# A change to a kernel

A Trainium2 kernel in raw Bass. Each change is traced through the code before it is run; then its result is given, and at the end why.

## The inputs

From the reference program:

~~~python
D_MODEL = 1024
BATCH = 1
SEQ = 256
DEPTH = 1
HG_HEADS = 4
HG_DK = 128
HG_DV = 128
HG_KEY_WIDTH = HG_HEADS * HG_DK
HG_WIDTH = HG_HEADS * HG_DV
HG_CHUNK = 64
MB_HEADS = 8
MB_DH = 64
MB_WIDTH = MB_HEADS * MB_DH
MB_BLOCK = 256
MB_TOPK = 3
MB_QCHUNK = 16
REL_BUCKETS = 32
REL_MAX_DIST = 128
N_GROUPS = 4
EXPERTS_PER_GROUP = 8
N_EXPERTS = N_GROUPS * EXPERTS_PER_GROUP
TOP_K = 2
EXPERT_HIDDEN = 512
MOE_BLOCK = 128
DN_ALPHA = (2.0 * DEPTH) ** 0.25
DN_BETA = (8.0 * DEPTH) ** -0.25
NORM_EPS = 1e-5
IN_SIZES = (HG_KEY_WIDTH, HG_KEY_WIDTH, HG_WIDTH, HG_WIDTH, MB_WIDTH, MB_WIDTH, MB_WIDTH, D_MODEL, D_MODEL)
IN_COLS = sum(IN_SIZES)
DEPTH_2 = 2
FOX_HEADS = 8
FOX_HEAD_DIM = 64
DIFF_HEADS = 4
DIFF_HEAD_DIM = 64
DIFF_V_DIM = 2 * DIFF_HEAD_DIM
FOX_WIDTH = FOX_HEADS * FOX_HEAD_DIM
DIFF_WIDTH = DIFF_HEADS * DIFF_V_DIM
MIX_WIDTH = FOX_WIDTH + DIFF_WIDTH
D_FF = 2816
Q_BLOCK = 128
ROPE_THETA = 10000.0
FFN_RES_WEIGHT = 0.5
IN_COLS_2 = int(sum(IN_SPLITS))
def setup_inputs(seed=0):
    out = dict(first_inputs(seed))
    for name, value in second_inputs(seed + 1).items():
        if name != "x":
            out[name + "_2"] = value
    return out
def setup_inputs(seed=0):
    import zlib
    import numpy as np
    out = dict(_drawn_inputs(seed))
    spreads = {}
    factors = {'lb_logits': 3.875,
     'hg_norm_g': 2.798,
     'rel_bias': 3.114,
     'b_group': 4.058,
     'b_expert': 4.35,
     'ffn1_norm_2': 4.287,
     'lambda_q1_2': 4.528,
     'diff_subln_2': 17.005,
     'ffn2_norm_2': 5.815,
     'final_norm_2': 7.493,
     'mix_norm_2': 2.973,
     'lambda_q2_2': 3.714,
     'lambda_k2_2': 3.305}
    for name, (base, spread) in spreads.items():
        noise = np.random.default_rng([zlib.crc32(name.encode()), seed]).standard_normal(out[name].shape)
        drawn = base * np.exp(spread * noise) if base else spread * noise
        out[name] = __import__('jax').numpy.asarray(drawn.astype(out[name].dtype))
    for name, factor in factors.items():
        out[name] = (out[name] * factor).astype(out[name].dtype)
    return out
~~~

## The kernel

This version passes the check below. Parts that the changes do not touch are left out, as marked.

~~~python
import math
from contextlib import ExitStack
import numpy as np
import concourse.bass as bass
from concourse import mybir
F32 = mybir.dt.float32
F32R = mybir.dt.float32r
I32 = mybir.dt.int32
ALU = mybir.AluOpType
ACT = mybir.ActivationFunctionType
AX = mybir.AxisListType
P = 128
T = 256
TT = T // P
D = 1024
KB = D // P
# ... lines 17 to 19 left out
MB_HEADS = 8
DH = 64
BUCKETS = 32
# ... lines 23 to 25 left out
EXPERTS = GROUPS * PER_GROUP
ROUTED = GROUPS + EXPERTS
TOP_K = 2
# ... lines 29 to 34 left out
PER_SLOT = 24
SLOT = PER_SLOT * P
RING = 8
PLACES = (6, 7, 0, 1, 5)
# ... lines 39 to 41 left out
VCOLS = 256
V_SLOTS = 4
T_BLOCKS = 36
# ... lines 45 to 50 stand in the diff
WITH_FORGET = MIX_ORDER.index("v2")
FORGET_BANKS = (6, 7)
HEADS_AT = ("d0", "d1", "d2", "d3", "f0", "f1", "f2", "f3")
# ... lines 54 to 63 left out
WINDOWS = T // WIN
GROUP = P // WIN
ASSIGNED = T * TOP_K
# ... lines 67 to 69 left out
LOCAL = T
SEEN = (slice(0, P), slice(P, 3 * P))
# ... lines 72 to 80 left out
    at, out = 0, {}
# ... lines 82 to 93 left out
def kind_count(u, kind):
    return sum(what == kind for what, _ in projection_units()[:u + 1])
# ... lines 96 to 98 left out
    n = i // 3
    return n if n < V_FIRST else n + V_SLOTS
def quarter_at(n):
# ... lines 102 to 114 stand in the diff
FIRST_SPLIT = FIRST_SLOTS + 2 * (THIRDS - 1)
FIRST_H = KB + PAIRS + 2 + KB
class Chain:
# ... lines 118 to 133 left out
def program(nc, x_in, first_w, moe_w, layer_w, consts_in, late_in, iota_in, params_in, rows_in, b_v_in, out):
    ctx = ExitStack()
    with ctx:
        def sb(name, shape, dt=F32):
            return ctx.enter_context(nc.sbuf_tensor(name, shape, dt))
        def overlaid(name, shape, before, parts, after):
            with nc.sbuf_tensor(name, shape, F32) as first:
                pass
            if before:
                sb(f"{name}_before", [P, before])
            later = [sb(part, [P, *s], F32R) for part, s in parts.items()]
            if after:
                sb(f"{name}_after", [P, after])
            return first, *later
        sems = {}
        def S(name):
            if name not in sems:
                sems[name] = ctx.enter_context(nc.semaphore(name))
            return sems[name]
# ... lines 153 to 160 left out
        ring, lo_first, w_hi, lo_last = overlaid("ring", [P, RING, SLOT], 0, {
            "lo_first": (2, SLOT), "w_hi": (HI_BUFS, SLOT), "lo_last": (3, SLOT)}, 0)
        x_t = sb("x_t", [P, KB, T])
        h_t = sb("h_t", [P, KB, T])
        sq = sb("sq", [P, KB, T])
        stat = sb("stat", [P, 4, T])
        vtok, hid_vtok = overlaid("vtok", [P, TT, D], 0, {"hid_vtok": (4, 2, T)}, 0)
        probs, hid_probs = overlaid("probs", [P, 4, TT, T], 0, {"hid_probs": (4, 2, T)}, 0)
        probs_t, hid_probs_t = overlaid("probs_t", [P, 2, TT, T], 0, {"hid_probs_t": (2, 2, T)}, 0)
        small = sb("small", [P, 4, 4, TT])
        meta = sb("meta", [1, 2 * EXPERTS], I32)
# ... lines 172 to 178 left out
        ffs = sb("ffs", [P, 6, TT, 8])
        band = sb("band", [P, 8, SUB])
        decays = sb("decays", [P, 2, 4 * NSUB])
# ... lines 182 to 191 stand in the diff
            at, got = 0, {}
            for name, shape in sizes.items():
                n = math.prod(shape)
                v = area[:, at:at + n]
                if len(shape) > 1:
                    names = "abcd"[:len(shape)]
                    v = v.rearrange(f"p ({' '.join(names)}) -> p {' '.join(names)}", **dict(zip(names, shape)))
                got[name] = v
# ... lines 200 to 208 stand in the diff
        band_p = h_t[:, :, :].rearrange("p (r h) t -> p r h t", r=2)
        attended = sq[:, 4:8, :]
        band_rows = stat[:, 0, :]
        hg_scores = h_t[:, 0:6, :].rearrange("p n t -> p (n t)").rearrange("p (h n t) -> p h n t", h=4, n=3)
        wide = h_t[:, :, :].rearrange("p n (d t) -> p n d t", d=SUB)
        bias_row = probs_t[0:8, 0, :, :].rearrange("p a t -> p (a t)")
        AREA_SLOTS = EXPERT_SLOTS * SLOT
        iota, picked = area[:, AREA_SLOTS:AREA_SLOTS + WINDOWS * P], area[:, AREA_SLOTS + WINDOWS * P:AREA_SLOTS + 10 * P]\
# ... lines 217 to 233 left out
        forget_masks = (h_t[:, 0:6, :].rearrange("p n t -> p (n t)").rearrange("p (h k) -> p h k", k=3 * P),
                        area[:, AREA - 6 * T:AREA].rearrange("p (h k) -> p h k", k=3 * P))
# ... lines 236 to 238 left out
        scratch = nc.dram_tensor("bias_rows_dram", [8, 2 * T], F32, kind="Internal").ap()
        forget_rows = nc.dram_tensor("forget_rows_dram", [8, T], F32, kind="Internal").ap()
# ... lines 241 to 258 stand in the diff
            place = PLACES[n % FIRST_RAW]
            return lo_first[:, place, :] if place < 2 else lo_last[:, place - 5, :]
        def first_hi(n):
            return w_hi[:, n % HI_BUFS, :]
        def first_split(n, third=THIRDS - 1):
            return THIRDS * n + third + 1 if n < 2 else n + 1 + 2 * (THIRDS - 1)
# ... lines 265 to 337 left out
                a_part_used(eng, q)
        def parts_of(at, c):
# ... lines 340 to 350 stand in the diff
                return hid_probs[:, c - 14, :, :]
            if c < 20:
                return hid_probs_t[:, c - 18, :, :]
            return hid_own[:, c - 20, :, :]
# ... lines 355 to 367 left out
        def a_part(q):
            n = q % LAYER_SLOTS
            odd = has_b(q) and (n if n < MIX_AT else n - FFN2_AT) % 2
            return slice(0, KB * P if odd else PART_A * P if has_b(q) else slot_width(q))
        def b_part(q):
            return slice(a_part(q).stop, SLOT)
        EXPERT_SLOT_USED = ("expert_slot0_used", "expert_slot1_used", "expert_slot2_used", "down_done")
# ... lines 375 to 386 stand in the diff
        seen = probs[:, :, :, :].rearrange("p u j t -> p u (j t)")[:, :, 0:3 * P]
        seen_t = probs_t[:, :, :, :].rearrange("p u j t -> p u (j t)")[:, :, 0:3 * P]
# ... lines 389 to 396 stand in the diff
            for n in range(FIRST_SLOTS):
                if n == 0:
                    for i, landed in enumerate(third_landed):
                        cols = slice(THIRD * i, THIRD * (i + 1))
                        sp.dma_start(first_raw(0)[:, cols], first_w[0][:, cols]).then_inc(landed, 16)
                    sp.dma_start(params[:], params_in).then_inc(S("params_loaded"), 16)
                    continue
                if n == 2:
                    sp.dma_start(rows[:], rows_in).then_inc(S("tables_loaded"), 16)
                    sp.dma_start(consts[:], consts_in).then_inc(S("tables_loaded"), 16)
# ... lines 407 to 439 stand in the diff
            settled(sp)
            for q in range(LAYERS * LAYER_SLOTS):
                at = q % len(PLACES)
                if q == len(PLACES) - 1:
                    sp.wait_ge(S("moe_done"), 1)
                elif q >= len(PLACES):
                    slot_consumed(sp, q - len(PLACES))
                cols = slice(0, slot_width(q))
                sp.dma_start(ring[:, PLACES[at], cols], layer_w[q][:, cols]).then_inc(layer_full[at], 16)
                layer, n = divmod(q - len(PLACES), LAYER_SLOTS)
                for i in PARTNERS_AFTER.get(n - MIX_AT, ()):
                    pair = slice(2 * i, 2 * i + 2)
                    sp.wait_ge(S("qk_read"), PAIRED * layer + i + 1)
                    for b in range(P // 32):
                        to, of = slice(32 * b, 32 * b + 32), slice(32 * (b ^ 1), 32 * (b ^ 1) + 32)
                        sp.dma_start(partner[to, pair, :], qk[of, pair, :]).then_inc(partner_landed[i % 2], 16)
                if layer >= 0 and n - MIX_AT == SPREAD_AFTER:
                    sp.wait_ge(S("ncum_ready"), layer + 1)
                    sp.dma_start(forget_rows, ncum[0:8, :]).then_inc(S("ncum_stored"), 16)
                    sp.wait_ge(S("ncum_stored"), 16 * (layer + 1))
                    sp.wait_ge(S("rope_done"), 4 * (layer + 1))
                    for i in range(2):
                        src = bass.AP(tensor=forget_rows.tensor, offset=4 * i * T, ap=[[0, P], [T, 4], [1, T]])
                        sp.dma_start(forget_masks[i][:, :, P:3 * P], src).then_inc(S(f"forget_landed{i}"), 16)
            for p in range(PAIRS):
                pair = slice(2 * p, 2 * p + 2)
                sp.wait_ge(S("h_made"), p + 1)
                sp.dma_start(out[:, pair, :], h_t[:, pair, :]).then_inc(S("stored"), 16)
            sp.wait_ge(S("stored"), 16 * PAIRS)
        @block.gpsimd
        def _(pool):
            own = Chain(pool, S("pool_own"))
            pool.memset(h_t[:], 0.0).then_inc(S("band_p_zero"), 1)
# ... lines 473 to 480 left out
            src = bass.AP(tensor=copies.tensor, offset=P - 1, ap=[[rows_of - 1, P], [2 * T, MB_HEADS], [1, LOCAL]])
            pool.dma_start(bias, src).then_inc(S("bias_moved"), 16)
# ... lines 483 to 490 left out
            def normalised(layer, n):
                pool.wait_ge(S("pair_recip_ready"), 8 * layer + n + 1)
                first = 2 * (n % 2)
# ... lines 494 to 509 left out
            def scaled(layer, f):
                for c in range(CHUNKS):
                    n = CHUNKS * (2 * layer + f) + c
                    pool.wait_ge(S("gate_scaled"), n + 1)
                    up = gate_pair[:, n % 2, 1, :]
# ... lines 515 to 528 left out
            for p in range(PAIRS):
                pair = slice(2 * p, 2 * p + 2)
# ... lines 531 to 548 left out
        def _(pe):
            def half(bank, i, parts=P):
# ... lines 551 to 557 left out
            def second_norm_sums():
                for p in range(PAIRS):
                    pe.wait_ge(S("x_updates"), PAIRS + p + 1)
                    for k in (2 * p, 2 * p + 1):
                        last = pe.matmul(half(0, 0), ones, x_t[:, k, :], start=k == 0, stop=k == KB - 1)
# ... lines 563 to 569 left out
                for i in range(2):
                    pe.wait_ge(S("folded"), 3 + i)
                    for k in (4 + 2 * i, 5 + 2 * i):
                        for j in range(TT):
                            last = pe.matmul(ps[1][:, j:j + 1], h_t[:, k, j * P:(j + 1) * P], ones[:, 0:1],
# ... lines 575 to 810 left out
            for j in range(2, KB):
# ... lines 812 to 815 left out
                for k in range(KB):
                    last = out_block(j, k)
                if j % 2:
                    last.then_inc(S("wide_done"), 1)
                elif j == 6:
                    last.then_inc(S("slot_used"), 1)
# ... lines 822 to 829 left out
            pe.matmul(half(0, 0), ones, x_t[:, KB - 1, :], start=False, stop=True).then_inc(S("sum_ready"), 1)
# ... lines 831 to 855 left out
            for j in range(TT):
                for k in range(KB):
                    last = pe.transpose(ps[4 + 2 * j + k // 4][:, k % 4 * P:(k % 4 + 1) * P],
                                        h_t[:, k, j * P:(j + 1) * P], ident)
            last.then_inc(S("x_tok_done"), 1)
# ... lines 861 to 878 left out
            def combine(start, told=None):
                for side in range(2):
                    for g in range(GROUP):
                        rows_of = slice(WIN * g, WIN * (g + 1))
                        m = pe.matmul(half(4 + g, side), y[rows_of, side, :], share_t[rows_of, :],
# ... lines 884 to 893 stand in the diff
            pe.wait_ge(S("combine_zero"), 1)
# ... lines 895 to 905 stand in the diff
                    settled(pe)
                    for j in range(TT):
                        for g in range(GROUP):
                            m = pe.matmul(ps[2][WIN * g:WIN * (g + 1), 0:T], pick[:, j, :],
                                          x_tok[:, j, T * g:T * (g + 1)], start=j == 0, stop=j == TT - 1)
                    m.then_inc(S("picked_done"), 1)
                    pe.wait_ge(S("picked_ready"), before + w + 1)
                    settled(pe)
                    for side in range(2):
                        m = pe.transpose(ps[1][:, P * (1 + side):P * (2 + side)], picked[:, side, :], ident)
                    m.then_inc(S("picked_turned"), 1)
# ... lines 917 to 923 stand in the diff
                                          start=k == 0, stop=k == KB - 1)
                        if k == 2:
                            m.then_inc(S("expert_slot0_used"), 1)
                        elif k == 5:
                            m.then_inc(S("expert_slot1_used"), 1)
                    m.then_inc(S("up_done"), 1)
                    pe.wait_ge(S("y_ready"), before + w + 1)
# ... lines 931 to 935 left out
                    pe.wait_ge(S("hid_ready"), before + w + 1)
                    settled(pe)
                    pe.transpose(ps[1][:, 0:P], two["hid"], ident).then_inc(S("hid_turned"), 1)
# ... lines 939 to 945 stand in the diff
                                          start=k == 0, stop=k == 3)
                        if k == 0:
                            m.then_inc(S("expert_slot2_used"), 1)
                    m.then_inc(S("down_done"), 1)
            with pe.Fori(0, ROUNDS) as turn:
# ... lines 951 to 957 stand in the diff
            def norm_sum(value):
                pe.wait_ge(S("sq_summed"), value - 1)
                pe.matmul(half(norm_bank(value), 0), ones, sq[:, 0, :], start=True, stop=True).then_inc(S("sum_ready"), 1)
# ... lines 961 to 975 left out
            def swiglu(layer, f):
# ... lines 977 to 1010 left out
                def down(j):
# ... lines 1012 to 1030 left out
            def mixer(layer):
# ... lines 1032 to 1038 left out
                def project(u):
# ... lines 1040 to 1046 left out
                    for part, k in sorted(order, key=lambda n: n[1]) if u == 0 else order:
# ... lines 1048 to 1051 left out
                        first = part == k == 0 if u == 0 else k == 0
# ... lines 1053 to 1095 left out
                def turn(n):
# ... lines 1097 to 1201 left out
        def _(act):
# ... lines 1203 to 1206 left out
            def squares(waited, value):
                for p in range(PAIRS):
                    act.wait_ge(S(waited), PAIRS * (value - 1) + p + 1)
                    settled(act)
                    pair = slice(2 * p, 2 * p + 2)
# ... lines 1212 to 1227 left out
            def split_hi(n):
# ... lines 1229 to 1231 left out
                if n < 2:
                    for i in range(THIRDS):
                        if n == 0:
                            act.wait_ge(third_landed[i], 16)
                        cols = slice(THIRD * i, THIRD * (i + 1))
                        act.copy(first_hi(n)[:, cols], first_raw(n)[:, cols]).then_inc(S("hi_a_ready"), 1)
                    return
                cols = slice(0, first_width(n))
                act.copy(first_hi(n)[:, cols], first_raw(n)[:, cols]).then_inc(S("hi_a_ready"), 1)
            act.wait_ge(S("x_loaded"), 16)
            for k in range(KB):
                act.copy(wide_hi(k), x_t[:, k, :]).then_inc(S("h_hi_ready"), 1)
# ... lines 1244 to 1247 left out
            def copy_band():
                act.wait_ge(S("band_done"), SUB)
                act.copy(band_rows, ps[4][:, 0:T]).then_inc(S("band_rows_ready"), 1)
            def copy_levels():
                act.wait_ge(S("level_done"), 4)
                act.wait_ge(S("intra_ready"), 1)
                for m in range(3):
                    n = SUB << m
                    src = ps[(2, 3, 6)[m]][:, :].rearrange("p (h j c l) -> p h j c l", h=4, j=TT, l=n)
# ... lines 1257 to 1267 left out
            def evacuate(u):
# ... lines 1269 to 1274 left out
                for side in range(2):
                    b = BLOCK_ORDER[i + side]
                    src, by = ps[bank][:, side * T:(side + 1) * T], param("b_in", b)
# ... lines 1278 to 1289 left out
                    else:
                        if b == 32:
                            act.wait_ge(S("level_ready"), 1)
                        m = act.activation(gate_rows(b - 20), src, ACT.Sigmoid, bias=by)
                m.then_inc(S("proj_read"), 1)
            def attended_hi(n):
                act.wait_ge(S("score_done"), PAIRS)
                act.wait_ge(S("o_copied"), n + 1)
                act.copy(ab_hi(4 + n), attended[:, n, :]).then_inc(S("h_hi_ready"), 1)
# ... lines 1299 to 1305 stand in the diff
            split_hi(1)
            split_hi(2)
# ... lines 1308 to 1371 left out
            for k in range(4):
                act.activation(h_t[:, k, :], x_t[:, k, :], ACT.Copy, scale=param("ln1_g", k)).then_inc(S("router_in"), 1)
# ... lines 1374 to 1381 left out
            act.copy(stat[:, 1, :], ps[1][:, T:2 * T]).then_inc(S("router_in"), 1)
# ... lines 1383 to 1392 left out
            with act.Fori(0, EXPERTS) as e:
                packed = act.value_load(meta[0:1, bass.ds(e, 1)], min_val=1,
                                        max_val=16 * (EXPERTS + ASSIGNED // WIN) + WINDOWS)
                before, passes = packed // 16, packed % 16
                with act.Fori(0, passes) as w:
                    act.wait_ge(S("picked_done"), before + w + 1)
                    settled(act)
                    act.copy(picked, ps[2][:, 0:T].rearrange("p (s n) -> p s n", s=2)).then_inc(S("picked_ready"), 1)
                    act.wait_ge(S("up_done"), before + w + 1)
                    settled(act)
                    act.activation(two["sg"], ps[0][:, 0:P], ACT.Silu).then_inc(S("moe_silu"), 1)
                    act.wait_ge(S("share_turned"), before + w + 1)
                    settled(act)
                    act.copy(share_t, ps[2][:, T:2 * T]).then_inc(S("share_t_ready"), 1)
                    act.wait_ge(S("down_done"), before + w + 1)
                    settled(act)
                    act.copy(y, ps[3][:, 0:T].rearrange("p (s n) -> p s n", s=2)).then_inc(S("y_ready"), 1)
            act.copy(lbs[:, 0:1], lbs[:, 4:5]).then_inc(S("moe_done"), 1)
# ... lines 1411 to 1417 stand in the diff
                act.copy(hi_of(q)[:, cols], ring[:, PLACES[q % len(PLACES)], cols]).then_inc(S("hi_a_ready"), 1)
            def hi_b(q):
                if has_b(q) and q < LAYERS * LAYER_SLOTS:
                    cols = b_part(q)
                    act.copy(hi_of(q)[:, cols], ring[:, PLACES[q % len(PLACES)], cols]).then_inc(S("hi_b_ready"), 1)
            def hi_parts(at, c):
                for q, part in parts_of(at, c):
# ... lines 1425 to 1428 left out
            def square(p):
                pair = slice(2 * p, 2 * p + 2)
                act.activation(sq[:, pair, :], x_t[:, pair, :], ACT.Square).then_inc(S("sq_ready"), 1)
            def pair_hi(value, p):
                act.wait_ge(S("x_updates"), PAIRS * (1 + value) + p + 1)
                for k in (2 * p, 2 * p + 1):
                    act.activation(h_hi[:, k, :], x_t[:, k, :], ACT.Copy, scale=norm_gain(value, k))\
                        .then_inc(S("h_hi_ready"), 1)
# ... lines 1437 to 1506 left out
            def second_norm_made(p):
                act.wait_ge(S("scaled"), 4 + KB + p + 1)
                for k in (2 * p, 2 * p + 1):
                    m = act.activation(x_t[:, k, :], x_t[:, k, :], ACT.Identity, scale=param("ln2_g", k),
                                       bias=param("ln2_b", k))
                m.then_inc(S("x_updates"), 1)
            def mixer(layer):
                at = LAYER_SLOTS * layer + MIX_AT
                value = 3 * layer + 2
                def evacuate(u):
# ... lines 1517 to 1519 left out
                    for j in range(TT):
                        src = ps[FORGET_BANKS[j]][:, 0:VCOLS] if u == WITH_FORGET else \
# ... lines 1522 to 1544 left out
                def diff_root(i):
                    pair = h_t[:, 2 * i:2 * i + 2, :]
# ... lines 1547 to 1625 left out
        def _(dve):
# ... lines 1627 to 1783 left out
            def residual_scaled(p):
                pair = x_t[:, 2 * p:2 * p + 2, :]
# ... lines 1786 to 1858 left out
            def next_level(m):
                n = SUB << (m - 1)
                total = decays[:, (m - 1) % 2, 0:4 * T // n].rearrange("p (b two) -> p b two", two=2)
                dve.wait_ge(S("level_done"), m)
# ... lines 1863 to 1877 left out
            def attended_lo(n):
                dve.wait_ge(S("h_hi_ready"), KB + n + 1)
                tt(ab_lo(4 + n), attended[:, n, :], ab_hi(4 + n).bitcast(F32), ALU.subtract).then_inc(S("h_ready"), 1)
# ... lines 1881 to 1891 left out
            def hg_norm(i):
# ... lines 1893 to 1895 left out
                pair = slice(2 * i, 2 * i + 2)
                tt(h_t[:, pair, :], grow[:, pair, :], halves(6 + i), ALU.mult).then_inc(S("hg_normed"), 1)
# ... lines 1898 to 1904 stand in the diff
                own(tt(sq[:, j, :], ps[j % 4][:, 0:T], gate_rows(j), ALU.mult))
                own(tt(stat[:, j % 2, :], ps[j % 4][:, T:2 * T], gate_rows(KB + j), ALU.mult))
                tt(sq[:, j, :], sq[:, j, :], stat[:, j % 2, :], ALU.add).then_inc(S("mixed_ready"), 1)
            def mixed_wide_lo(j):
                dve.wait_ge(S("h_hi_ready"), FIRST_H - KB + j + 1)
                tt(wide_lo(j), sq[:, j, :], wide_hi(j).bitcast(F32), ALU.subtract).then_inc(S("h_ready"), 1)
# ... lines 1911 to 2001 left out
            for p in range(PAIRS):
                pair = x_t[:, 2 * p:2 * p + 2, :]
# ... lines 2004 to 2342 left out
            for p in range(PAIRS):
                pair = h_t[:, 2 * p:2 * p + 2, :]
                tt(pair, pair, over(ps[0][:, T:2 * T], 2), ALU.mult).then_inc(S("h_made"), 1)
def constant_tables():
# ... lines 2347 to 2349 left out
    half = BUCKETS // 2
# ... lines 2351 to 2382 left out
def flat(*parts):
    return np.concatenate([p.reshape(P, -1) for p in parts], axis=1)
def slots(a, n):
    full = np.zeros((P, n * SLOT), np.float32)
    full[:, :a.shape[1]] = a
    return full.reshape(P, n, SLOT).transpose(1, 0, 2)
def token_major(w):
    out = []
    for v in range(w.shape[1] // VCOLS):
        part = w[:, v * VCOLS:(v + 1) * VCOLS].reshape(KB, P, VCOLS).transpose(1, 0, 2)
# ... lines 2393 to 2396 left out
FORGET = slice(3 * MB_HEADS * DH, 3 * MB_HEADS * DH + 8)
def layouts(i):
    w, b = i["w_in"][0], i["b_in"][0]
    at = {}
    first = 0
    for name, n in (("q", 512), ("f", 512), ("v", 512), ("g", 512), ("mq", 512), ("mk", 512), ("mv", 512),
                    ("ga", 1024), ("gb", 1024)):
        at[name] = slice(first, first + n)
        first += n
    early, later = ("q", "f", "g"), ("mq", "mk", "ga", "gb")
    blocks = slots(flat(*[sub_blocks(w[:, at[n]]) for n in ("q", "f", "mq", "mk", "g", "ga", "gb")]), T_BLOCKS // 3)
    value_slots = token_major(np.concatenate([w[:, at["v"]], w[:, at["mv"]]], axis=1))
    ab = np.concatenate([sub_blocks(i["w_proj_a"][0]), sub_blocks(i["w_proj_b"][0])], axis=2)
    router = np.concatenate([i["w_group"][0], i["w_expert"][0]], axis=1).reshape(KB, P, ROUTED).transpose(1, 0, 2)
# ... lines 2411 to 2421 stand in the diff
        for first, name in ((0, "ffn1"), (FFN2_AT, "ffn2")):
            gu, down = i[f"{name}_w_gate_up_2"][n], i[f"{name}_w_down_2"][n]
            gate_up = np.stack([sub_blocks(gu[:, :D_FF]), sub_blocks(gu[:, D_FF:])], axis=2)
            layer_w[at_n + first:at_n + first + GU_SLOTS] = slots(flat(gate_up), GU_SLOTS)
            by_block = down.reshape(CHUNKS, P, KB, P).transpose(1, 2, 0, 3)
            for j in range(KB):
                layer_w[at_n + first + GU_SLOTS + j] = slots(flat(by_block[:, j]), 1)[0]
        w2 = i["w_in_2"][n]
        fq, fk, fv, _, dq, dk, dv = np.split(w2, np.cumsum([512, 512, 512, 8, 512, 512]), axis=1)
# ... lines 2431 to 2434 left out
        for u, (what, j) in enumerate(MIX_ORDER):
            j = int(j)
            if u == WITH_FORGET:
                both = np.concatenate([dv[:, (j - 2) * VCOLS:(j - 1) * VCOLS], w2[:, FORGET]], axis=1)
# ... lines 2439 to 2476 left out
~~~

## The check

Each version is built for the chip and then run in the instruction-level simulator with its race detector on. The run must end, and the outputs must be finite and agree with the reference within bounds. A version can fail by a data race, a semaphore race, a deadlock, NaN or inf, wrong values, a read of memory that it has not written, or a refusal by the build. The simulator fills memory that was never written with NaN and refuses most reads of bytes that still belong to an earlier tile.

## Change 1, to the kernel above

~~~diff
--- before.py
+++ after.py
@@ -45,6 +45,7 @@
 FIRST_SLOTS = 16 + 6
 EXPERT_SLOTS = 4
 MOE_SLOTS = EXPERTS * EXPERT_SLOTS
+EXPERT_PAIRS = EXPERT_SLOTS // 2
 WIN = 32
 PAIRED = 8
 MIX_ORDER = ("d0", "d1", "v2", "d2", "d3", "f0", "f1", "v3", "f2", "f3", "v0", "v1")
@@ -102,13 +103,11 @@
     return 4 + n // 4, n % 4
 BAND_AT = [quarter_at(n) for n in (4, 5, 9, 10, 13, 15, 16, 18, 19, 24, 25, 28, 31, 32, 35, 36)]
 AB_AT, OUT_AT = 16, 64
-MOE_RING = (0, 1, 6, 7, 5, 3, 4, 2)
+MOE_RING = (0, 1, 6, 7, 2, 3, 4, 5)
 EXPERT_SETS = 3
-AREA_FULL = (0, 2, 1, 3)
 ROUNDS = EXPERTS // EXPERT_SETS
 LAST_EXPERTS = EXPERTS % EXPERT_SETS
 FIRST_FULL = [len(range(i, FIRST_SLOTS, FIRST_RAW)) if i < FIRST_RAW else 1 for i in range(len(PLACES))]
-LAYER_FULL = [n + (ROUNDS if i < EXPERT_SLOTS else 0) for i, n in enumerate(FIRST_FULL)]
 THIRDS = 3
 FIRST_UNREAD = 8
 THIRD = SLOT // THIRDS
@@ -182,10 +181,9 @@
         r_tok = sb("r_tok", [P, TT])
         AREA = 13824
         SPLIT = 2 * (KB + 3) * T
-        area, hi_front, skip_front, lo_front, hi_back, lo_back, _, h_split, hid_own = overlaid(
+        area, hid_front, _, h_split, hid_own = overlaid(
             "area", [P, AREA], 0,
-            {"hi_front": (4, T), "skip_front": (8, T), "lo_front": (4, T), "hi_back": (4, T), "lo_back": (4, T),
-             "skip_back": (AREA - SPLIT - 24 * T,),
+            {"hid_front": (20, T), "skip_back": (AREA - SPLIT - 20 * T,),
              "h_split": (2, KB, T), "hid_own": (3, 2, T)}, 0)
         h_hi, h_lo = h_split[:, 0], h_split[:, 1]
         def carve(sizes, limit=AREA):
@@ -200,9 +198,9 @@
                 at += n
             assert at <= limit, at
             return got
-        one = carve({"q": (4, T), "f": (4, T), "g": (4, T), "k": (4, T), "mq": (4, T), "mk": (4, T),
-                     "grow": (4, T), "gates_mid": (4, T), "x_hi_end": (4, T), "bias": (MB_HEADS, LOCAL),
-                     "gates": (8, T)})
+        one = carve({"mq": (4, T), "mk": (4, T), "k": (4, T), "bias": (MB_HEADS, LOCAL), "q": (4, T),
+                     "g": (4, T), "grow": (4, T), "gates_mid": (4, T), "gates": (8, T), "f": (4, T),
+                     "x_hi_end": (6, T)})
         q_hg, f_hg, g_hg, k_hg = one["q"], one["f"], one["g"], one["k"]
         mq, mk, grow, bias = one["mq"], one["mk"], one["grow"], one["bias"]
         b_v = one["gates"][:, 0:4, :].rearrange("p a t -> p (a t)")
@@ -241,18 +239,17 @@
         copies = nc.dram_tensor("bias_copies_dram", [P, MB_HEADS * 2 * T], F32, kind="Internal").ap()
         bank = ctx.enter_context(nc.psum_tensor("bank", [P, 8, 512], F32))
         ps = [bank[:, i, :] for i in range(8)]
-        ring_full = [S(f"ring_full{i}") for i in range(RING)]
         partner_landed = [S("even_partner_landed"), S("odd_partner_landed")]
         def gate_rows(b):
             return one["gates"][:, b, :] if b < 8 else one["gates_mid"][:, b - 8, :] if b < 12 else f_hg[:, b - 12, :]
         def wide_hi(k):
-            return lo_last[:, 0, (8 + k) * T:(9 + k) * T] if k < 4 else h_hi[:, k - 4, :]
+            return lo_last[:, 0, (8 + k) * T:(9 + k) * T] if k < 4 else hid_own[:, k // 2 - 2, k % 2, :]
         def wide_lo(k):
             return lo_last[:, 0, k * T:(k + 1) * T]
         def ab_hi(k):
-            return hi_front[:, k, :] if k < 4 else hi_back[:, k - 4, :]
+            return hid_vtok[:, k, 0, :] if k < 4 else hid_probs[:, k - 4, 0, :]
         def ab_lo(k):
-            return lo_front[:, k, :] if k < 4 else lo_back[:, k - 4, :]
+            return hid_vtok[:, k, 1, :] if k < 4 else hid_probs[:, k - 4, 1, :]
         def first_raw(n):
             return ring[:, PLACES[n % FIRST_RAW], :]
         def first_lo(n):
@@ -340,11 +337,8 @@
             q = at + c // 3 * 2
             return ((q, "a"),) if c % 3 == 0 else ((q, "b"), (q + 1, "a")) if c % 3 == 1 else ((q + 1, "b"),)
         def hid_split(c):
-            at = 2 * c
-            for part in (hi_front, skip_front, lo_front, hi_back):
-                if at < part.shape[1]:
-                    return part[:, at:at + 2, :]
-                at -= part.shape[1]
+            if c < 10:
+                return hid_front[:, 2 * c:2 * c + 2, :]
             if c < 14:
                 return hid_vtok[:, c - 10, :, :]
             if c < 18:
@@ -375,12 +369,15 @@
         def settled(eng):
             eng.sem_inc(S("waits_passed"), 1)
         layer_full = [S(f"layer_full{i}") for i in range(len(PLACES))]
-        moe_full = ring_full + [layer_full[i] for i in AREA_FULL]
-        third_landed = layer_full[0], layer_full[4], ring_full[RING - 1]
+        pair_full = [S(f"pair_full{i}") for i in range(EXPERT_SETS * EXPERT_PAIRS)]
+        third_landed = layer_full[0], layer_full[4], S("last_third_landed")
         def moe_slot(m):
             return ring[:, MOE_RING[m], :] if m < RING else area[:, (m - RING) * SLOT:(m - RING + 1) * SLOT]
-        def moe_fills(m):
-            return 16 * FIRST_FULL[AREA_FULL[m - RING]] if m >= RING else 16 * (m == RING - 1)
+        def moe_pair(i):
+            if 2 * i < RING:
+                first = MOE_RING[2 * i]
+                return ring[:, first:first + 2, :].rearrange("p a n -> p (a n)")
+            return area[:, (2 * i - RING) * SLOT:(2 * i + 2 - RING) * SLOT]
         diff_stat = ffs[:, 3, 0, :]
         first_bias = negb_tile[:, 4:12]
         ones, ident = const("ones"), const("ident")
@@ -389,8 +386,9 @@
         block = ctx.enter_context(nc.Block())
         @block.sync
         def _(sp):
-            def fill(m, src):
-                sp.dma_start(moe_slot(m), src).then_inc(moe_full[m], 16)
+            def fill(m):
+                half = slice(m % 2 * SLOT, (m % 2 + 1) * SLOT)
+                sp.dma_start(moe_slot(m), moe_w[m // 2][:, half]).then_inc(pair_full[m // 2], 16)
             def slot_of(w, at):
                 return w[bass.ds(at, 1)].rearrange("a p n -> (a p) n")
             sp.dma_start(x_t[:], x_in).then_inc(S("x_loaded"), 16)
@@ -407,33 +405,48 @@
                 if n >= FIRST_RAW:
                     first_slot_used(sp, n - FIRST_RAW)
                 sp.dma_start(first_raw(n), first_w[n]).then_inc(layer_full[n % FIRST_RAW], 16)
+                if n == FIRST_SLOTS - 5:
+                    sp.wait_ge(S("level_done"), 4)
+                    fill(RING)
+                    fill(RING + 1)
                 if n == V_FIRST:
                     everywhere = bass.AP(tensor=b_v_in.tensor, offset=0, ap=[[0, P], [1, V_SLOTS * VCOLS]])
                     sp.dma_start(b_v, everywhere).then_inc(S("tables_loaded"), 16)
+            sp.wait_ge(S("mixed_ready"), 4)
+            fill(RING + 2)
             sp.wait_ge(S("mixed_ready"), KB)
-            sp.wait_ge(S("hi_a_ready"), first_split(FIRST_SLOTS - 2))
-            for m in (RING, RING + 1, RING + 3):
-                fill(m, moe_w[m])
+            fill(RING + 3)
             for m, n in ((0, 18), (1, 19), (5, 19), (2, 20), (6, 20), (4, 21), (7, 21)):
                 first_slot_used(sp, n)
-                fill(m, moe_w[m])
-            fill(RING + 2, moe_w[RING + 2])
+                fill(m)
             sp.wait_ge(S("logits_done"), 2)
-            fill(3, moe_w[3])
+            fill(3)
             sp.wait_ge(S("meta_ready"), 1)
-            def refill(done, held, source):
-                before = sp.value_load(meta[0:1, bass.ds(EXPERTS + done + 1, 1)], min_val=1,
-                                       max_val=EXPERTS + ASSIGNED // WIN)
-                for i in range(EXPERT_SLOTS):
-                    sp.wait_ge(S(EXPERT_SLOT_USED[i]), before)
-                    fill(EXPERT_SLOTS * held + i, source(i))
+            def passes_until(done):
+                return sp.value_load(meta[0:1, bass.ds(EXPERTS + done + 1, 1)], min_val=1,
+                                     max_val=EXPERTS + ASSIGNED // WIN)
+            def refill(done, held, source, pairs=EXPERT_PAIRS):
+                before = passes_until(done)
+                for i in range(pairs):
+                    sp.wait_ge(S(EXPERT_SLOT_USED[2 * i + 1]), before)
+                    pair = EXPERT_PAIRS * held + i
+                    sp.dma_start(moe_pair(pair), source(i)).then_inc(pair_full[pair], 16)
+                return before
             with sp.Fori(0, ROUNDS - 1) as turn:
                 for held in range(EXPERT_SETS):
                     done = EXPERT_SETS * turn + held
-                    refill(done, held, lambda i: slot_of(moe_w, EXPERT_SLOTS * (done + EXPERT_SETS) + i))
+                    refill(done, held, lambda i: slot_of(moe_w, EXPERT_PAIRS * (done + EXPERT_SETS) + i))
             for held in range(LAST_EXPERTS):
                 done = EXPERTS - LAST_EXPERTS - EXPERT_SETS + held
-                refill(done, held, lambda i: moe_w[EXPERT_SLOTS * (done + EXPERT_SETS) + i])
+                source = lambda i: moe_w[EXPERT_PAIRS * (done + EXPERT_SETS) + i]
+                if held < LAST_EXPERTS - 1:
+                    refill(done, held, source)
+                    continue
+                before = refill(done, held, source, EXPERT_PAIRS - 1)
+                pair = EXPERT_PAIRS * (held + 1) - 1
+                for i, landed in enumerate((pair_full[pair], S("last_slot_full"))):
+                    sp.wait_ge(S(EXPERT_SLOT_USED[EXPERT_SLOTS - 2 + i]), before)
+                    sp.dma_start(moe_slot(2 * pair + i), source(EXPERT_PAIRS - 1)[:, i * SLOT:(i + 1) * SLOT])                        .then_inc(landed, 16)
             before = sp.value_load(meta[0:1, 2 * EXPERTS - 1:2 * EXPERTS], min_val=1,
                                    max_val=EXPERTS + ASSIGNED // WIN)
             sp.wait_ge(S("down_done"), before)
@@ -884,10 +897,13 @@
                                       start=start and side == 0, stop=True, skip_group_check=True)
                         if told and side:
                             m.then_inc(S(told), 1)
-            def expert_weights(n0, at, turn):
-                m = n0 + at // SLOT
-                if at % SLOT < D:
-                    pe.wait_ge(moe_full[m], moe_fills(m) + 16 + 16 * turn)
+            def expert_weights(held, at, turn, last):
+                m = EXPERT_SLOTS * held + at // SLOT
+                if last and at // SLOT == EXPERT_SLOTS - 1:
+                    if at % SLOT < D:
+                        pe.wait_ge(S("last_slot_full"), 16)
+                elif at % (2 * SLOT) < D:
+                    pe.wait_ge(pair_full[m // 2], 32 + 16 * turn)
                     settled(pe)
                 return moe_slot(m)[:, at % SLOT:at % SLOT + D]
             pe.wait_ge(S("x_tok_ready"), 1)
@@ -895,11 +911,10 @@
             combine(True)
             keep_clock(3, 0)
             pe.wait_ge(S("meta_ready"), 1)
-            def expert(turn, held):
+            def expert(turn, held, last=False):
                 packed = pe.value_load(meta[0:1, bass.ds(EXPERT_SETS * turn + held, 1)], min_val=1,
                                        max_val=16 * (EXPERTS + ASSIGNED // WIN) + WINDOWS)
                 before, passes = packed // 16, packed % 16
-                n0 = EXPERT_SLOTS * held
                 with pe.Fori(0, passes) as w:
                     pe.wait_ge(S("share_t_ready"), before + w + 1)
                     pe.wait_ge(S("select_ready"), before + w + 1)
@@ -917,7 +932,7 @@
                     pe.wait_ge(S("picked_t_ready"), before + w + 1)
                     settled(pe)
                     for k in range(KB):
-                        weights = expert_weights(n0, k * D, turn)
+                        weights = expert_weights(held, k * D, turn, last)
                         tokens = picked_t[:, k % 2, k // 2 * WIN:(k // 2 + 1) * WIN]
                         for g in range(GROUP):
                             m = pe.matmul(ps[0][WIN * g:WIN * (g + 1), 0:T], tokens, weights[:, T * g:T * (g + 1)],
@@ -939,7 +954,7 @@
                     pe.wait_ge(S("hid_t_ready"), before + w + 1)
                     settled(pe)
                     for k in range(4):
-                        weights = expert_weights(n0, (KB + k) * D, turn)
+                        weights = expert_weights(held, (KB + k) * D, turn, last)
                         tokens = two["hid_t"][:, k * WIN:(k + 1) * WIN]
                         for g in range(GROUP):
                             m = pe.matmul(ps[3][WIN * g:WIN * (g + 1), 0:T], tokens, weights[:, T * g:T * (g + 1)],
@@ -951,7 +966,7 @@
                 for held in range(EXPERT_SETS):
                     expert(turn, held)
             for held in range(LAST_EXPERTS):
-                expert(ROUNDS, held)
+                expert(ROUNDS, held, held == LAST_EXPERTS - 1)
             pe.wait_ge(S("moe_done"), 1)
             combine(False, "wide_done")
             second_norm_sums()
@@ -1299,7 +1314,7 @@
             def hg_hi(i):
                 act.wait_ge(S("hg_normed"), i + 1)
                 pair = slice(2 * i, 2 * i + 2)
-                act.copy(hi_front[:, pair, :], h_t[:, pair, :]).then_inc(S("h_hi_ready"), 1)
+                act.copy(hid_vtok[:, pair, 0, :], h_t[:, pair, :]).then_inc(S("h_hi_ready"), 1)
             def mixed_wide_hi(j):
                 act.wait_ge(S("mixed_ready"), j + 1)
                 act.copy(wide_hi(j), sq[:, j, :]).then_inc(S("h_hi_ready"), 1)
@@ -1411,7 +1426,7 @@
             def hi_a(q):
                 if q >= LAYERS * LAYER_SLOTS:
                     return
-                act.wait_ge(layer_full[q % len(PLACES)], 16 * (LAYER_FULL[q % len(PLACES)] + q // len(PLACES) + 1))
+                act.wait_ge(layer_full[q % len(PLACES)], 16 * (FIRST_FULL[q % len(PLACES)] + q // len(PLACES) + 1))
                 if q >= HI_BUFS:
                     slot_consumed(act, q - HI_BUFS)
                 cols = a_part(q)
@@ -1898,7 +1913,7 @@
             def hg_lo(i):
                 dve.wait_ge(S("h_hi_ready"), KB + PAIRS + i + 1)
                 pair = slice(2 * i, 2 * i + 2)
-                tt(lo_front[:, pair, :], h_t[:, pair, :], hi_front[:, pair, :].bitcast(F32), ALU.subtract)\
+                tt(hid_vtok[:, pair, 1, :], h_t[:, pair, :], hid_vtok[:, pair, 0, :].bitcast(F32), ALU.subtract)\
                     .then_inc(S("h_ready"), 1)
             def mix(j):
                 dve.wait_ge(S("ab_done"), j + 1)
@@ -2411,11 +2426,12 @@
     first_w = np.concatenate([
         blocks[:V_FIRST], value_slots[list(V_ORDER)], blocks[V_FIRST:],
         slots(flat(ab, sub_blocks(i["w_out"][0]), router), 6)])
-    moe_w = np.empty((MOE_SLOTS, P, SLOT), np.float32)
+    moe_w = np.empty((MOE_SLOTS // 2, P, 2 * SLOT), np.float32)
     for e in range(EXPERTS):
         up = i["w_gate_up"][0, e].reshape(KB, P, 2, GROUP, P).transpose(1, 0, 3, 2, 4)
         down = i["w_down"][0, e].reshape(4, P, D).transpose(1, 0, 2)
-        moe_w[4 * e:4 * e + 4] = slots(flat(up, down), 4)
+        both = flat(up, down).reshape(P, EXPERT_PAIRS, 2 * SLOT)
+        moe_w[EXPERT_PAIRS * e:EXPERT_PAIRS * (e + 1)] = both.transpose(1, 0, 2)
     layer_w = np.empty((LAYERS * LAYER_SLOTS, P, SLOT), np.float32)
     for n in range(LAYERS):
         at_n = n * LAYER_SLOTS
~~~

### Trace

1. Hunks in order.
- `EXPERT_PAIRS` = 2.
- `MOE_RING` becomes (0,1,6,7,2,3,4,5). `AREA_FULL` and `LAYER_FULL` are removed.
- `area` overlay: `hid_front` (20T), `skip_back`, `h_split`, `hid_own`.
- `carve` order changes; `x_hi_end` becomes 6T.
- `ring_full` is removed.
- `wide_hi(4..7)` goes to `hid_own`; `ab_hi`/`ab_lo` go to `hid_vtok` and `hid_probs`.
- `hid_split` uses `hid_front`.
- `pair_full` ×6 and `last_third_landed` are new, as is `moe_pair`.
- sync: `fill(m)`, early area fills, paired refills, a split last pair.
- PE: `expert_weights` waits, `last`.
- ACT and DVE: `hg_hi`, `hg_lo`, and the `hi_a` count.
- Host: `moe_w` holds pairs.

2. Overlay arithmetic. T=256. `hid_front` is 5120 elements. `skip_back` is 13824-5632-5120 = 3072. `h_split` starts at 8192 and is 4096 long. `hid_own` runs 12288..13824. Before, 24T + 2048 also put `h_split` at 8192. `overlaid` returns the first tensor plus four parts, for five names on the left. `hid_split(c)` for c=0..9 covers 0..20T, the same addresses as before, and every pair stays inside the tensor.

3. New carve, in T: mq 0-4, mk 4-8, k 8-12, bias 12-20, q 20-24, g 24-28, grow 28-32, gates_mid 32-36, gates 36-44, f 44-48, x_hi_end 48-54. The end is 54·256 = 13824, which satisfies `assert at <= limit`. `wide_hi(4..7)` are `hid_own` rows (0,0),(0,1),(1,0),(1,1), i.e. 48T-52T, inside the reserved `x_hi_end` and clear of gates and f.

4. Does `wide_hi` collide with `iota`? `iota` is `area[:, 12288:13312]`, exactly 48T-52T. The old gates occupied 44T-52T, so the old load of `iota` had to follow `mix(7)`. Now it must also follow the output projection's reads of `wide_hi(4..7)`. The lines that load `iota` are left out, so no printed line establishes a fault or closes this one.

5. Shared bytes of `vtok`. `hid_vtok[:, 0:2]` covers 0..1024, token tile 0 of both value sets. Could MB attention still read it when `hg_hi(0)` writes? `hg_lo` waits `h_hi_ready >= KB + PAIRS + i + 1` and `attended_lo` waits `KB + n + 1`, so the intended count places four `attended_hi` increments before the `hg_hi` ones on ACT. `attended_hi(3)` waits `o_copied >= 4`, so all attended products have been made from `vtok`. The HG values precede `hg_normed`. This closes on those counts.

6. Shared bytes of `probs`. `attended_hi(n)` writes `hid_probs[:, n, 0, :]`, within `probs[:, n]`, after `score_done >= PAIRS` and `o_copied >= n+1`. Could a later pair still read that plane? For n=3 every pair is over. For n=0..2 the answer depends on which planes each pair uses and where the calls stand; both are left out. The `score_done` wait alone concerns the PE's scores, not the probabilities made from them. This remains the riskiest new write.

7. Early area fills. At n=17 sync waits `level_done >= 4` and fills m=8 (0-12T: mq, mk, k) and m=9 (12T-24T: bias, q). Matmuls complete in issue order, so the fourth level bounds earlier PE readers of q and k. Score and bias readers are in left-out lines; the carve groups exactly these five names. The fill of slot 17 has also passed `first_slot_used(sp, 13)`. Deadlock? Slots 18-21 are withheld until the levels end, but layout puts ab/out/router weights in slots 16-21, while projections use 0-15; levels feed `copy_levels` and the later norm, not the reverse. No cycle appears.

8. Later fills. m=10 covers 24T-36T: g, grow, gates_mid. `mixed_ready >= 4` means `mix(0..3)` have read `gate_rows(8..11)`; the printed `hg_norm` use of grow feeds `hg_hi`, hence the ab products. m=11 covers gates and f; `mixed_ready >= KB` covers rows 0-7 and 12-15. The removed `hi_a_ready` wait guarded nothing now in these bytes, since `ab_hi`/`ab_lo` have left the area and `wide_hi` lies above 48T.

9. Ring fills. The overlay puts `w_hi` at ring 2-4 and `lo_last` at 5-7. `FIRST_RAW`=4 fits the five-place table and `HI_BUFS`=3 fits the ring of eight. Raw 18,19,20,21 occupy ring 0,1,6,7; hi copies occupy 2,3,4,2. m=0,1 follow 18,19; m=5 (ring 3) follows 19; m=2 (ring 6) and m=6 (ring 4) follow 20; m=4 (ring 2) follows 21; m=7 (ring 5) follows 21, as old m=4 in that place did; m=3 (ring 7) follows `logits_done`. The exchange of m=4 and m=7 leaves both after slot 21.

10. Pair shapes. Pairs 0-3 are ring (0,1),(6,7),(2,3),(4,5), all adjacent; pairs 4,5 are area 0..6144 and 6144..12288. Source and destination are [128, 6144]. On the host, 8192+4096 = 12288 = 2·6144, and pair 2e+i holds the old slots 4e+2i and 4e+2i+1.

11. Pair counts. Two initial DMAs raise a pair to 32; PE waits `32 + 16 * turn`. The Trainium skill's DMA page warns that a shared semaphore's intermediate value identifies no data, but the first wait is for the complete 32. Each refill follows PE use, so turn 1 needs 48 and turn 9 needs 176. Expert 30 at turn 10 needs 192: 32 + 9 loop refills + 1. Expert 31 uses pairs 2 and 3: pair 3's slot 6 supplies the sixteenth increment group to 192, and slot 7 supplies `last_slot_full` = 16. Waits fall at offsets 0 and 6144, and at 9216 for the last expert. No count is short.

12. Refill safety. Pair 0 waits `expert_slot1_used`, emitted at k=5, past 6144; pair 1 waits `down_done`. For the last pair, `expert_slot2_used` follows the matmul at 8192..9216 and covers slot 6; `down_done` covers slot 7. PE completion order makes these bounds cover earlier matmuls.

13. The last-slot branch has no `settled(pe)`. The wait itself still precedes the matmul; `settled` only raises `waits_passed`, and no printed line waits on that total.

14. Layer counts. Area fills no longer touch `layer_full`, so `FIRST_FULL` alone is right: place 0 has 6 loads, and `layer_full[4]` has one third, including `third_landed`. At the end ring 6,7,0,1 held expert 30, released by the final `down_done` wait; ring 5 holds expert 31's last slot, and q=4 waits `moe_done`. Semaphores: eight removed, eight added.

15. Every printed count, address and shape agrees. The riskiest accesses are `attended_hi` on `probs`, bounded visibly by `o_copied` only for its own pair, and `wide_hi` over `iota`. A race there is possible but rests on left-out lines, so a pass is forecast with that reservation.

Verdict before the run: it passes the check (chance of passing: 62 in 100).

### Result

The version passed the check. It also gave the right result on a Trainium2 chip.

## Why change 1 passed

A near version failed with a semaphore race:

~~~text
SemaphoreRace: SP (I-92) increments semaphore 110:layer_full0 from 80 to 96 and is not ordered after Activation (I-10245)'s wait for it >= 80, which can be met by SP (I-88) (incremented it to 80) and also by this update: on hardware the wait may pass after either.
~~~

From that version to this one (the hunks that bear on the fault; 8 others are left out):

~~~diff
--- before.py
+++ after.py
@@ -103,11 +104,9 @@
 BAND_AT = [quarter_at(n) for n in (4, 5, 9, 10, 13, 15, 16, 18, 19, 24, 25, 28, 31, 32, 35, 36)]
 AB_AT, OUT_AT = 16, 64
-MOE_RING = (0, 1, 6, 7, 5, 3, 4, 2)
+MOE_RING = (0, 1, 6, 7, 2, 3, 4, 5)
 EXPERT_SETS = 3
-AREA_FULL = (0, 2, 1, 3)
 ROUNDS = EXPERTS // EXPERT_SETS
 LAST_EXPERTS = EXPERTS % EXPERT_SETS
 FIRST_FULL = [len(range(i, FIRST_SLOTS, FIRST_RAW)) if i < FIRST_RAW else 1 for i in range(len(PLACES))]
-LAYER_FULL = [n + (ROUNDS if i < EXPERT_SLOTS else 0) for i, n in enumerate(FIRST_FULL)]
 THIRDS = 3
 FIRST_UNREAD = 8
@@ -372,10 +370,13 @@
             eng.sem_inc(S("waits_passed"), 1)
         layer_full = [S(f"layer_full{i}") for i in range(len(PLACES))]
-        moe_full = ring_full + [layer_full[i] for i in AREA_FULL]
-        third_landed = layer_full[0], layer_full[4], ring_full[RING - 1]
+        pair_full = [S(f"pair_full{i}") for i in range(EXPERT_SETS * EXPERT_PAIRS)]
+        third_landed = layer_full[0], layer_full[4], S("last_third_landed")
         def moe_slot(m):
             return ring[:, MOE_RING[m], :] if m < RING else area[:, (m - RING) * SLOT:(m - RING + 1) * SLOT]
-        def moe_fills(m):
-            return 16 * FIRST_FULL[AREA_FULL[m - RING]] if m >= RING else 16 * (m == RING - 1)
+        def moe_pair(i):
+            if 2 * i < RING:
+                first = MOE_RING[2 * i]
+                return ring[:, first:first + 2, :].rearrange("p a n -> p (a n)")
+            return area[:, (2 * i - RING) * SLOT:(2 * i + 2 - RING) * SLOT]
         diff_stat = ffs[:, 3, 0, :]
         first_bias = negb_tile[:, 4:12]
@@ -386,6 +387,7 @@
         @block.sync
         def _(sp):
-            def fill(m, src):
-                sp.dma_start(moe_slot(m), src).then_inc(moe_full[m], 16)
+            def fill(m):
+                half = slice(m % 2 * SLOT, (m % 2 + 1) * SLOT)
+                sp.dma_start(moe_slot(m), moe_w[m // 2][:, half]).then_inc(pair_full[m // 2], 16)
             def slot_of(w, at):
                 return w[bass.ds(at, 1)].rearrange("a p n -> (a p) n")
@@ -406,32 +408,44 @@
                 if n == FIRST_SLOTS - 5:
                     sp.wait_ge(S("level_done"), 4)
-                    fill(RING, moe_w[RING])
-                    fill(RING + 1, moe_w[RING + 1])
+                    fill(RING)
+                    fill(RING + 1)
                 if n == V_FIRST:
                     everywhere = bass.AP(tensor=b_v_in.tensor, offset=0, ap=[[0, P], [1, V_SLOTS * VCOLS]])
                     sp.dma_start(b_v, everywhere).then_inc(S("tables_loaded"), 16)
             sp.wait_ge(S("mixed_ready"), 4)
-            fill(RING + 2, moe_w[RING + 2])
+            fill(RING + 2)
             sp.wait_ge(S("mixed_ready"), KB)
-            fill(RING + 3, moe_w[RING + 3])
+            fill(RING + 3)
             for m, n in ((0, 18), (1, 19), (5, 19), (2, 20), (6, 20), (4, 21), (7, 21)):
                 first_slot_used(sp, n)
-                fill(m, moe_w[m])
+                fill(m)
             sp.wait_ge(S("logits_done"), 2)
-            fill(3, moe_w[3])
+            fill(3)
             sp.wait_ge(S("meta_ready"), 1)
-            def refill(done, held, source):
-                before = sp.value_load(meta[0:1, bass.ds(EXPERTS + done + 1, 1)], min_val=1,
-                                       max_val=EXPERTS + ASSIGNED // WIN)
-                for i in range(EXPERT_SLOTS):
-                    sp.wait_ge(S(EXPERT_SLOT_USED[i]), before)
-                    fill(EXPERT_SLOTS * held + i, source(i))
+            def passes_until(done):
+                return sp.value_load(meta[0:1, bass.ds(EXPERTS + done + 1, 1)], min_val=1,
+                                     max_val=EXPERTS + ASSIGNED // WIN)
+            def refill(done, held, source, pairs=EXPERT_PAIRS):
+                before = passes_until(done)
+                for i in range(pairs):
+                    sp.wait_ge(S(EXPERT_SLOT_USED[2 * i + 1]), before)
+                    pair = EXPERT_PAIRS * held + i
+                    sp.dma_start(moe_pair(pair), source(i)).then_inc(pair_full[pair], 16)
+                return before
             with sp.Fori(0, ROUNDS - 1) as turn:
                 for held in range(EXPERT_SETS):
                     done = EXPERT_SETS * turn + held
-                    refill(done, held, lambda i: slot_of(moe_w, EXPERT_SLOTS * (done + EXPERT_SETS) + i))
+                    refill(done, held, lambda i: slot_of(moe_w, EXPERT_PAIRS * (done + EXPERT_SETS) + i))
             for held in range(LAST_EXPERTS):
                 done = EXPERTS - LAST_EXPERTS - EXPERT_SETS + held
-                refill(done, held, lambda i: moe_w[EXPERT_SLOTS * (done + EXPERT_SETS) + i])
+                source = lambda i: moe_w[EXPERT_PAIRS * (done + EXPERT_SETS) + i]
+                if held < LAST_EXPERTS - 1:
+                    refill(done, held, source)
+                    continue
+                before = refill(done, held, source, EXPERT_PAIRS - 1)
+                pair = EXPERT_PAIRS * (held + 1) - 1
+                for i, landed in enumerate((pair_full[pair], S("last_slot_full"))):
+                    sp.wait_ge(S(EXPERT_SLOT_USED[EXPERT_SLOTS - 2 + i]), before)
+                    sp.dma_start(moe_slot(2 * pair + i), source(EXPERT_PAIRS - 1)[:, i * SLOT:(i + 1) * SLOT])                        .then_inc(landed, 16)
             before = sp.value_load(meta[0:1, 2 * EXPERTS - 1:2 * EXPERTS], min_val=1,
                                    max_val=EXPERTS + ASSIGNED // WIN)
@@ -1411,5 +1427,5 @@
                 if q >= LAYERS * LAYER_SLOTS:
                     return
-                act.wait_ge(layer_full[q % len(PLACES)], 16 * (LAYER_FULL[q % len(PLACES)] + q // len(PLACES) + 1))
+                act.wait_ge(layer_full[q % len(PLACES)], 16 * (FIRST_FULL[q % len(PLACES)] + q // len(PLACES) + 1))
                 if q >= HI_BUFS:
                     slot_consumed(act, q - HI_BUFS)
~~~

The early area fill was the easiest place to break. At `n == FIRST_SLOTS - 5` (slot 17), `fill(RING)` runs while first-layer slots are still arriving. Slots 0, 4, 8, 12, 16 and 20 count on `layer_full[0]`, so slot 16 brings it to 80.

In the near version `fill` used `moe_full`, whose entry for `RING` was `layer_full[AREA_FULL[0]]`, the same semaphore. That explains SP (I-88) reaching 80 and I-92 taking it to 96 without being ordered after Activation's wait for 80. I-92 is likely that fill and the wait likely slot 16's in `split_hi`; its wait line is left out. `level_done` orders the area's bytes, not Activation's wait.

This version sends the fill to `.then_inc(pair_full[m // 2], 16)`, so `layer_full` counts only first-slot and layer loads, and `hi_a` uses `FIRST_FULL`.

The starting kernel shared the semaphore safely: the fills followed all first loads and `sp.wait_ge(S("hi_a_ready"), first_split(FIRST_SLOTS - 2))`, and `RING + 2`, sharing `layer_full[1]`, came after `first_slot_used(sp, 21)`.

The deciding rule is that an increment able to meet a wait without being counted by it must be ordered after the wait or after the increments that the wait counted; the message reports that I-92 is not ordered after the wait, and that the wait may pass after either increment. The DMA page's warning about two DMAs in flight on one semaphore is related.

The trace in hindsight. Step 14 decided it: "Area fills no longer touch `layer_full`". It used this for the layer counts only, and never said that the early fill on the old semaphore would have raced; step 15 ranked `attended_hi` and `wide_hi` as riskiest instead.

Step 11 is false in "supplies the sixteenth increment group to 192": pair 3 receives 2 + 9 + 1 = 12 groups, and 12 · 16 = 192. Step 12 is false in "past 6144": the `k == 5` matmul reads 5120 to 6144, ending there.

Steps 4 to 7 rested partly on left-out lines. The pass settles their doubts over `iota`, `probs` and the early fills for the simulator's race detector; the chip run shows only a right result.

To carry over. When a DMA is moved earlier, check every semaphore it increments against waits still pending on that semaphore, not only the bytes it overwrites; a wait that orders the bytes need not order the count.
